# A change to a kernel

A Trainium2 kernel in Tile. Each change is traced through the code before it is run; then its result is given, and at the end why.

## The inputs

From the reference program:

~~~python
D_MODEL = 1024
BATCH = 1
SEQ = 1024
DEPTH = 1
GRID_W = 64
CTX_LEN = 256
D_POOL = 1024
POOL_GROUPS = 4
POOL_WINDOWS = (2, 4, 8, 16)
POOL_GW = D_POOL // POOL_GROUPS
D_LRU = 1024
LRU_BLOCKS = 8
LRU_BW = D_LRU // LRU_BLOCKS
LRU_CONV_W = 4
LRU_C = 8.0
D_FF = 3 * D_MODEL
FFN_CONV_W = 3
N_MOD = 6
EPS = 1e-6
D_IN = D_POOL + 2 * D_LRU + 2 * D_MODEL
SPLITS = (D_POOL, D_POOL + D_LRU, D_POOL + 2 * D_LRU, D_POOL + 2 * D_LRU + D_MODEL)
kernel_name = 'hybrid_pool_rglru_convffn_dit_block'
_drawn_inputs = setup_inputs
def setup_inputs(seed: int = 0) -> dict:
    key = jax.random.key(seed)
    ks = jax.random.split(key, 32)
    f32 = jnp.float32
    def nrm(k, shape, scale):
        return jax.random.normal(k, shape, f32) * scale
    p_lam = jax.random.uniform(ks[19], (DEPTH, 2, D_LRU), f32, 0.9, 0.999)
    return {
        'x': nrm(ks[0], (BATCH, SEQ, D_MODEL), 1.0),
        'c': nrm(ks[1], (BATCH, D_MODEL), 1.0),
        'ctx': nrm(ks[2], (BATCH, CTX_LEN, D_MODEL), 1.0),
        'c_ctx': nrm(ks[3], (D_MODEL,), 1.0),
        'w_mod': nrm(ks[4], (DEPTH, D_MODEL, N_MOD * D_MODEL), D_MODEL ** -0.5),
        'b_mod': nrm(ks[5], (DEPTH, N_MOD * D_MODEL), 0.01),
        'g_pre_mix': 1.0 + nrm(ks[6], (DEPTH, D_MODEL), 0.05),
        'g_post_mix': 1.0 + nrm(ks[7], (DEPTH, D_MODEL), 0.05),
        'g_pre_ffn': 1.0 + nrm(ks[8], (DEPTH, D_MODEL), 0.05),
        'g_post_ffn': 1.0 + nrm(ks[9], (DEPTH, D_MODEL), 0.05),
        'w_in': nrm(ks[10], (DEPTH, D_MODEL, D_IN), D_MODEL ** -0.5),
        'pool_w': nrm(ks[11], (DEPTH, POOL_GROUPS, POOL_GW, POOL_GW), POOL_GW ** -0.5),
        'pool_scale': 1.0 + nrm(ks[12], (DEPTH, D_POOL), 0.1),
        'lru_conv_w': nrm(ks[13], (DEPTH, LRU_CONV_W, D_LRU), LRU_CONV_W ** -0.5),
        'lru_conv_b': nrm(ks[14], (DEPTH, D_LRU), 0.01),
        'lru_wa': nrm(ks[15], (DEPTH, 2, LRU_BLOCKS, LRU_BW, LRU_BW), LRU_BW ** -0.5),
        'lru_ba': nrm(ks[16], (DEPTH, 2, D_LRU), 0.01),
        'lru_wx': nrm(ks[17], (DEPTH, 2, LRU_BLOCKS, LRU_BW, LRU_BW), LRU_BW ** -0.5),
        'lru_bx': nrm(ks[18], (DEPTH, 2, D_LRU), 0.01),
        'lru_lambda': jnp.log(p_lam) - jnp.log1p(-p_lam),
        'w_proj_pool': nrm(ks[20], (DEPTH, D_POOL, D_MODEL), D_POOL ** -0.5),
        'w_proj_lru': nrm(ks[21], (DEPTH, D_LRU, D_MODEL), D_LRU ** -0.5),
        'w_out': nrm(ks[22], (DEPTH, D_MODEL, D_MODEL), D_MODEL ** -0.5),
        'w_up': nrm(ks[23], (DEPTH, D_MODEL, 2 * D_FF), D_MODEL ** -0.5),
        'ffn_conv_w': nrm(ks[24], (DEPTH, FFN_CONV_W, FFN_CONV_W, 1, D_FF), 1.0 / FFN_CONV_W),
        'ffn_conv_b': nrm(ks[25], (DEPTH, D_FF), 0.01),
        'w_down': nrm(ks[26], (DEPTH, D_FF, D_MODEL), D_FF ** -0.5),
    }
def setup_inputs(seed=0):
    import zlib
    import numpy as np
    out = dict(_drawn_inputs(seed))
    spreads = {}
    factors = {'ctx': 22.851,
     'b_mod': 3.164,
     'lru_conv_b': 6.088,
     'lru_ba': 64.0,
     'lru_bx': 39.628,
     'ffn_conv_b': 8.0}
    for name, (base, spread) in spreads.items():
        noise = np.random.default_rng([zlib.crc32(name.encode()), seed]).standard_normal(out[name].shape)
        drawn = base * np.exp(spread * noise) if base else spread * noise
        out[name] = __import__('jax').numpy.asarray(drawn.astype(out[name].dtype))
    for name, factor in factors.items():
        out[name] = (out[name] * factor).astype(out[name].dtype)
    return out
~~~

## The kernel

This version passes the check below.

~~~python
from contextlib import ExitStack
import concourse.bass as bass
import concourse.tile as tile
from concourse import mybir
from concourse.masks import make_identity
from concourse._compat import with_exitstack
F32 = mybir.dt.float32
F32R = mybir.dt.float32r
AF = mybir.ActivationFunctionType
ALU = mybir.AluOpType
PSUM = bass.MemoryType.PSUM
D = 1024
SEQ = 1024
CTX = 256
P = 128
KT = 8
ROWS = 16
COLS = 64
NF = 24
NB = 8
WINDOWS = (2, 4, 8, 16)
EPS = 1e-6
SX = SEQ + CTX
_VEC_PARTS = [
    ("b_mod", 16), ("g_pre_mix", 8), ("pool_scale", 8), ("lru_conv_w", 32), ("lru_conv_b", 8),
    ("lru_ba", 16), ("lru_bx", 16), ("lam", 16), ("ffn_conv_w", 216), ("ffn_conv_b", 24), ("cc", 16),
]
VOFF = {}
_o = 0
for _n, _w in _VEC_PARTS:
    VOFF[_n] = _o
    _o += _w
NV = _o
@with_exitstack
def block_kernel(ctx: ExitStack, tc: tile.TileContext, x, cx, vecs, rowv, icnt, w_mod, w_in, pool_w,
                 lru_w, w_pp, w_pl, w_out, w_up, w_down, out):
    nc = tc.nc
    V, A, G, T = nc.vector, nc.scalar, nc.gpsimd, nc.tensor
    cpool = ctx.enter_context(tc.tile_pool(name="cpool", bufs=1))
    gpool = ctx.enter_context(tc.tile_pool(name="gpool", bufs=1))
    small = ctx.enter_context(tc.tile_pool(name="small", bufs=1))
    H = lambda name: gpool.tile([P, 2, KT, 2, 512], F32R, name=name, tag="H")
    vec = cpool.tile([P, NV], F32, name="vec")
    nc.sync.dma_start(vec, vecs)
    def vcol(name, i, n=1):
        return vec[:, VOFF[name] + i:VOFF[name] + i + n]
    ident = cpool.tile([P, P], F32, name="ident")
    make_identity(nc, ident)
    yl_d = tc.dram_tile([KT, P, 2, SEQ], F32R, name="yl_d")
    yp_d = tc.dram_tile([KT, P, 2, SEQ], F32R, name="yp_d")
    sg_d = tc.dram_tile([KT, P, 2, SEQ], F32, name="sg_d")
    gl_d = tc.dram_tile([KT, P, SEQ], F32, name="gl_d")
    m_d = tc.dram_tile([KT, P, 2, SEQ], F32R, name="m_d")
    x1_d = tc.dram_tile([SEQ, D], F32, name="x1_d")
    ga2_d = tc.dram_tile([1, D], F32, name="ga2_d")
    nm = [0]
    def uid(s):
        nm[0] += 1
        return f"{s}{nm[0]}"
    def f32(ap):
        return ap.bitcast(F32)
    def split(hi, lo, src):
        A.copy(hi, src)
        V.tensor_sub(lo, src, f32(hi))
    def load_w(src, n=1024, tag="whl", shape=None, bufs=3, pool=None):
        raw = gpool.tile([P, n], F32, name=uid("raw"), tag="raw", bufs=3)
        nc.sync.dma_start(raw, src)
        w = (pool or gpool).tile([P, 2, n], F32R, name=uid("whl"), tag=tag, bufs=bufs)
        split(w[:, 0, :], w[:, 1, :], raw)
        return w
    def rstd_of(ss, n):
        nb = 3 if n == 1 else 1
        ms = small.tile([P, n], F32, name=uid("ms"), tag=f"ms{n}", bufs=nb)
        V.tensor_scalar(ms, ss, 1.0 / D, EPS, op0=ALU.mult, op1=ALU.add)
        y = small.tile([P, n], F32, name=uid("rs"), tag=f"rs{n}", bufs=nb)
        A.activation(y, ms, AF.Sqrt)
        V.reciprocal(y, y)
        q = small.tile([P, n], F32, name=uid("q"), tag=f"q{n}", bufs=nb)
        V.tensor_mul(q, y, y)
        V.tensor_mul(q, q, ms)
        V.tensor_scalar(q, q, -0.5, 1.5, op0=ALU.mult, op1=ALU.add)
        V.tensor_mul(y, y, q)
        return y
    cs = cpool.tile([P, KT, 2], F32, name="cs")
    ccv = vcol("cc", 0, 16).rearrange("p (k s) -> p k s", s=2)
    S1 = cpool.tile([P, KT, 2], F32, name="S1")
    B1 = cpool.tile([P, KT, 2], F32, name="B1")
    n4 = cpool.tile([P, 16], F32, name="n4")
    p4 = cpool.tile([P, 16], F32, name="p4")
    n8 = cpool.tile([P, 16], F32, name="n8")
    hba = vcol("lru_ba", 0, 32)
    def normed_rows(src, pool, tag, bufs, xT_of, psum, ptag, pbufs, n_tok):
        tiles = []
        ss = small.tile([P, n_tok], F32, name=uid("ss"), tag=f"ss{n_tok}")
        for j in range(n_tok):
            xs = pool.tile([P, D], F32, name=uid("xs"), tag=tag, bufs=bufs)
            nc.sync.dma_start(xs, src[j * P:(j + 1) * P, :])
            junk = psum.tile([P, D], F32, name=uid("jk"), tag=ptag, bufs=pbufs)
            A.activation(junk, xs, AF.Square, accum_out=ss[:, j:j + 1])
            tiles.append(xs)
        r = rstd_of(ss, n_tok)
        for j, xs in enumerate(tiles):
            V.tensor_scalar(xs, xs, r[:, j:j + 1], None, op0=ALU.mult)
            pt = psum.tile([P, KT, P], F32, name=uid("pt"), tag=ptag, bufs=pbufs)
            for k in range(KT):
                T.transpose(pt[:, k, :], xs[:, k * P:(k + 1) * P], ident)
            xT_of(j, pt)
    hx = H("hx")
    with tc.tile_pool(name="z0", bufs=1, reuse_waits="tile") as zp, \
            tc.tile_pool(name="z0p", bufs=1, space=PSUM, reuse_waits="tile") as pp:
        sg = small.tile([P, 16], F32, name="sgc", tag="t16")
        A.activation(sg, vcol("cc", 0, 16), AF.Sigmoid)
        V.tensor_mul(cs, ccv, sg.rearrange("p (k s) -> p k s", s=2))
        csr = zp.tile([P, 2, KT, 2], F32R, name="csr", tag="csr")
        split(csr[:, 0], csr[:, 1], cs)
        lam = vcol("lam", 0, 16)
        tt = lambda s: small.tile([P, 16], F32, name=uid(s), tag=s, bufs=1)
        e = tt("sp_e")
        V.tensor_scalar(e, lam, -1.0, None, op0=ALU.mult)
        V.tensor_tensor(e, e, lam, op=ALU.min)
        A.activation(e, e, AF.Exp)
        u1 = tt("sp_u")
        V.tensor_scalar(u1, e, 1.0, None, op0=ALU.add)
        l1 = tt("sp_l")
        A.activation(l1, u1, AF.Ln)
        V.tensor_scalar(u1, u1, -1.0, None, op0=ALU.add)
        eq = tt("sp_q")
        V.tensor_scalar(eq, u1, 0.0, None, op0=ALU.is_equal)
        V.tensor_add(u1, u1, eq)
        V.reciprocal(u1, u1)
        V.tensor_mul(l1, l1, u1)
        V.tensor_add(l1, l1, eq)
        V.tensor_mul(l1, l1, e)
        V.tensor_scalar(u1, lam, -1.0, 0.0, op0=ALU.mult, op1=ALU.max)
        V.tensor_add(l1, l1, u1)
        V.tensor_scalar(p4, l1, 4.0, None, op0=ALU.mult)
        V.tensor_scalar(n4, l1, -4.0, None, op0=ALU.mult)
        V.tensor_scalar(n8, l1, -8.0, None, op0=ALU.mult)
        V.tensor_scalar(hba, hba, 0.5, None, op0=ALU.mult)
        xT = [zp.tile([P, KT, 512], F32, name=f"xT{h}", tag=f"xT{h}") for h in range(2)]
        def put(h):
            def f(j, pt):
                A.copy(xT[h][:, :, j * P:(j + 1) * P], pt)
            return f
        normed_rows(x[0:512, :], zp, "xs", 4, put(0), pp, "pt", 1, 4)
        mp = pp.tile([2, 4, 512], F32, name="mp", tag="mp")
        for k in range(KT):
            for jj in range(2):
                wm = zp.tile([P, 1024], F32, name=uid("wm"), tag="wm", bufs=4)
                nc.sync.dma_start(wm, w_mod[k * P:(k + 1) * P, jj * 1024:(jj + 1) * 1024])
                wmr = zp.tile([P, 2, 1024], F32R, name=uid("wmr"), tag="wmr", bufs=3)
                split(wmr[:, 0, :], wmr[:, 1, :], wm)
                for i, (ci, wi) in enumerate(((0, 0), (0, 1), (1, 0))):
                    for j in range(2):
                        T.matmul(mp[:, 2 * jj + j, :], csr[:, ci, k, :], wmr[:, wi, j * 512:(j + 1) * 512],
                                 start=(k == 0 and i == 0), stop=(k == KT - 1 and i == 2))
        msb = zp.tile([2, 4, 512], F32, name="msb", tag="msb")
        A.copy(msb[:, 0:2, :], mp[:, 0:2, :])
        V.tensor_copy(msb[:, 2:4, :], mp[:, 2:4, :])
        mt = pp.tile([P, 16, 2], F32, name="mt", tag="mt")
        msf = msb.rearrange("p a b -> p (a b)")
        for j in range(16):
            T.transpose(mt[:, j, :], msf[:, j * P:(j + 1) * P], ident[0:2, 0:2])
        bm = vcol("b_mod", 0, 16)
        V.tensor_add(B1, mt[:, 0:8, :], bm[:, 0:8].unsqueeze(2).to_broadcast([P, 8, 2]))
        sc = small.tile([P, KT, 2], F32, name="sc", tag="scv")
        V.tensor_add(sc, mt[:, 8:16, :], bm[:, 8:16].unsqueeze(2).to_broadcast([P, 8, 2]))
        V.scalar_tensor_tensor(S1, sc, 1.0, vcol("g_pre_mix", 0, 8).unsqueeze(2).to_broadcast([P, 8, 2]),
                               op0=ALU.add, op1=ALU.mult)
        def modulate(dst_hi, dst_lo, src, k, which):
            A.activation(dst_hi, src, AF.Identity, scale=S1[:, k, which:which + 1], bias=B1[:, k, which:which + 1])
            V.tensor_scalar(src, src, S1[:, k, which:which + 1], B1[:, k, which:which + 1],
                            op0=ALU.mult, op1=ALU.add)
            V.tensor_sub(dst_lo, src, f32(dst_hi))
        for k in range(KT):
            modulate(hx[:, 0, k, 0, :], hx[:, 0, k, 1, :], xT[0][:, k, :], k, 0)
        normed_rows(x[512:1024, :], zp, "xs", 4, put(1), pp, "pt", 1, 4)
        for k in range(KT):
            modulate(hx[:, 1, k, 0, :], hx[:, 1, k, 1, :], xT[1][:, k, :], k, 0)
    def unit_mm(ps, w, act, n_act=2, extra=None):
        wv = w.rearrange("p h (k c) -> p h k c", c=P)
        for k in range(KT):
            for i, (wi, ai) in enumerate(((0, 0), (0, 1), (1, 0))):
                st, sp = (k == 0 and i == 0), (k == KT - 1 and i == 2)
                for h in range(n_act):
                    T.matmul(ps[:, h * 512:(h + 1) * 512], wv[:, wi, k, :], act(h, k, ai), start=st, stop=sp)
                if extra is not None:
                    T.matmul(extra[0], wv[:, wi, k, :], extra[1](k, ai), start=st, stop=sp)
    hx_act = lambda h, k, i: hx[:, h, k, i, :]
    with tc.tile_pool(name="z1", bufs=1, reuse_waits="tile") as zp, \
            tc.tile_pool(name="z1p", bufs=2, space=PSUM, reuse_waits="tile") as pp:
        def gate_unit(which, c):
            w = load_w(w_in[24 + 8 * which + c])
            ps = pp.tile([P, SEQ], F32, name=uid("pg"), tag="pu")
            unit_mm(ps, w, hx_act)
            s = zp.tile([P, SEQ], F32, name=uid("sg"), tag="sg", bufs=2)
            A.activation(s, ps, AF.Tanh, scale=0.5)
            G.dma_start(sg_d[c, :, which, :], s)
        for g in (3, 2, 1, 0):
            w = WINDOWS[g]
            inv = gpool.tile([P, SEQ], F32, name=uid("inv"), tag="raw", bufs=3)
            nc.sync.dma_start(inv, icnt[g:g + 1, :].to_broadcast([P, SEQ]))
            pw = load_w(pool_w[g], 512, tag="pw", bufs=2, pool=zp).rearrange("p h (o k c) -> p h o k c", o=2, k=2)
            ds = []
            for ci in range(2):
                c = 2 * g + ci
                wt = load_w(w_in[c])
                ps = pp.tile([P, SEQ], F32, name=uid("pu"), tag="pu")
                unit_mm(ps, wt, hx_act)
                pr = w // 2
                nr = ROWS + w - 1
                up = zp.tile([P, nr, COLS], F32, name=uid("up"), tag="up", bufs=2)
                G.memset(up[:, 0:pr, :], 0.0)
                if nr > pr + ROWS:
                    G.memset(up[:, pr + ROWS:nr, :], 0.0)
                A.copy(up[:, pr:pr + ROWS, :], ps.rearrange("p (r w) -> p r w", w=COLS))
                ncl = COLS + w - 1
                q = zp.tile([P, ROWS, ncl], F32, name=uid("q"), tag="q", bufs=2)
                G.memset(q[:, :, 0:pr], 0.0)
                if ncl > pr + COLS:
                    G.memset(q[:, :, pr + COLS:ncl], 0.0)
                xa = zp.tile([P, 2048], F32, name=uid("xa"), tag="xa", bufs=2)
                cur, n, step = up, nr, 1
                while step < w:
                    n -= step
                    if 2 * step == w:
                        dst = q[:, :, pr:pr + COLS]
                    else:
                        dst = xa[:, 0:n * COLS].rearrange("p (r w) -> p r w", w=COLS)
                    V.tensor_add(dst, cur[:, 0:n, :], cur[:, step:step + n, :])
                    cur, step = dst, 2 * step
                n, step = ncl, 1
                xv = xa[:, 0:SEQ].rearrange("p (r w) -> p r w", w=COLS)
                while step < w:
                    n -= step
                    dst = xv if 2 * step == w else q[:, :, 0:n]
                    V.tensor_add(dst, q[:, :, 0:n], q[:, :, step:step + n])
                    step *= 2
                V.tensor_mul(xa[:, 0:SEQ], xa[:, 0:SEQ], inv)
                V.tensor_sub(xv, xv, up[:, pr:pr + ROWS, :])
                d = zp.tile([P, 2, SEQ], F32R, name=uid("d"), tag="d", bufs=3)
                split(d[:, 0, :], d[:, 1, :], xa[:, 0:SEQ])
                ds.append(d)
                wu = load_w(w_in[16 + c])
                pu = pp.tile([P, SEQ], F32, name=uid("pu"), tag="pu")
                unit_mm(pu, wu, hx_act)
                gl = zp.tile([P, SEQ], F32, name=uid("gl"), tag="sg", bufs=2)
                A.activation(gl, pu, AF.Gelu_apprx_tanh)
                G.dma_start(gl_d[c], gl)
                if g >= 2:
                    gate_unit(0, c)
            for o in range(2):
                c = 2 * g + o
                ps = pp.tile([P, SEQ], F32, name=uid("pw"), tag="py")
                for k in range(2):
                    for i, (wi, ai) in enumerate(((0, 0), (0, 1), (1, 0))):
                        for h in range(2):
                            T.matmul(ps[:, h * 512:(h + 1) * 512], pw[:, wi, o, k, :],
                                     ds[k][:, ai, h * 512:(h + 1) * 512],
                                     start=(k == 0 and i == 0), stop=(k == 1 and i == 2))
                yp = zp.tile([P, 2, SEQ], F32R, name=uid("yp"), tag="yp", bufs=2)
                A.activation(yp[:, 0, :], ps, AF.Copy, scale=vcol("pool_scale", c))
                V.scalar_tensor_tensor(yp[:, 1, :], ps, vcol("pool_scale", c), f32(yp[:, 0, :]),
                                       op0=ALU.mult, op1=ALU.subtract)
                G.dma_start(yp_d[c], yp)
    with tc.tile_pool(name="z2", bufs=1, reuse_waits="tile") as zp, \
            tc.tile_pool(name="z2p", bufs=1, space=PSUM, reuse_waits="tile") as pp:
        hc = [zp.tile([P, KT, CTX], F32R, name=f"hc{i}", tag=f"hc{i}") for i in range(2)]
        xcT = zp.tile([P, KT, CTX], F32, name="xcT", tag="ylp")
        def putc(j, pt):
            A.copy(xcT[:, :, j * P:(j + 1) * P], pt)
        normed_rows(cx, zp, "sg", 2, putc, pp, "pu", 2, 2)
        for k in range(KT):
            modulate(hc[0][:, k, :], hc[1][:, k, :], xcT[:, k, :], k, 1)
        hc_act = lambda k, i: hc[i][:, k, :]
        def gate_unit(which, c):
            w = load_w(w_in[24 + 8 * which + c])
            ps = pp.tile([P, SEQ], F32, name=uid("pg"), tag="pu", bufs=2)
            unit_mm(ps, w, hx_act)
            s = zp.tile([P, SEQ], F32, name=uid("sg"), tag="sg", bufs=2)
            A.activation(s, ps, AF.Tanh, scale=0.5)
            G.dma_start(sg_d[c, :, which, :], s)
        LC = SEQ
        def lru(c):
            wt = load_w(w_in[8 + c])
            wg = load_w(lru_w[c], 512, tag="wg", bufs=1, pool=zp).rearrange("p h (m c) -> p h m c", c=P)
            ps = pp.tile([P, SEQ], F32, name=uid("pu"), tag="pu", bufs=2)
            pc = pp.tile([P, CTX], F32, name=uid("pc"), tag="pc", bufs=2)
            unit_mm(ps, wt, hx_act, extra=(pc, hc_act))
            xc = zp.tile([P, SX], F32, name=uid("xc"), tag="xc", bufs=2)
            cw = lambda j: vcol("lru_conv_w", j * 8 + c)
            for o, n, p in ((0, SEQ, ps), (LC, CTX, pc)):
                A.activation(xc[:, o:o + n], p, AF.Identity, scale=cw(2), bias=vcol("lru_conv_b", c))
                for j, s in ((0, 2), (1, 1)):
                    V.scalar_tensor_tensor(xc[:, o + s:o + n], p[:, 0:n - s], cw(j), xc[:, o + s:o + n],
                                           op0=ALU.mult, op1=ALU.add)
                V.scalar_tensor_tensor(xc[:, o:o + n - 1], p[:, 1:n], cw(3), xc[:, o:o + n - 1],
                                       op0=ALU.mult, op1=ALU.add)
            xp = zp.tile([P, 2, SX], F32R, name=uid("xp"), tag="xp", bufs=1)
            split(xp[:, 0, :], xp[:, 1, :], xc)
            gl = zp.tile([P, SEQ], F32, name=uid("gl"), tag="gl", bufs=1)
            nc.sync.dma_start(gl, gl_d[c])
            hs = []
            th2 = zp.tile([P, 2, SX], F32, name=uid("th"), tag="th", bufs=1)
            rs, is_ = [], []
            for d in range(2):
                gates = []
                for m, boff, tag in ((d, 0, "r"), (2 + d, 16, "i")):
                    pg = pp.tile([P, SEQ], F32, name=uid("pg"), tag="pg", bufs=1)
                    pgc = pp.tile([P, CTX], F32, name=uid("pc"), tag="pc", bufs=2)
                    for i, (wi, ai) in enumerate(((0, 0), (0, 1), (1, 0))):
                        for h in range(2):
                            T.matmul(pg[:, h * 512:(h + 1) * 512], wg[:, wi, m, :],
                                     xp[:, ai, h * 512:(h + 1) * 512], start=(i == 0), stop=(i == 2))
                        T.matmul(pgc, wg[:, wi, m, :], xp[:, ai, LC:SX], start=(i == 0), stop=(i == 2))
                    t = zp.tile([P, SX], F32, name=uid(tag), tag=tag, bufs=3 if tag == "i" else 2)
                    bc = hba[:, boff + d * 8 + c:boff + d * 8 + c + 1]
                    A.activation(t[:, 0:SEQ], pg, AF.Tanh, scale=0.5, bias=bc)
                    A.activation(t[:, LC:SX], pgc, AF.Tanh, scale=0.5, bias=bc)
                    gates.append(t)
                r, i_ = gates
                rs.append(r)
                is_.append(i_)
                cv = lambda t: t[:, d * 8 + c:d * 8 + c + 1]
                V.scalar_tensor_tensor(i_, i_, 1.0, xc, op0=ALU.add, op1=ALU.mult)
                th = th2[:, d, :]
                A.activation(th, r, AF.Tanh, scale=cv(p4), bias=cv(p4))
                a2 = zp.tile([P, SX], F32, name=uid("a2"), tag="a2", bufs=1)
                A.activation(a2, r, AF.Exp, scale=cv(n8), bias=cv(n8))
                A.activation(r, r, AF.Exp, scale=cv(n4), bias=cv(n4))
                V.scalar_tensor_tensor(th, a2, 1.0, th, op0=ALU.add, op1=ALU.mult)
            A.activation(th2, th2, AF.Sqrt, scale=0.25)
            for d in range(2):
                r, i_, th = rs[d], is_[d], th2[:, d, :]
                V.tensor_mul(th, th, i_)
                if d == 0:
                    V.tensor_tensor_scan(i_[:, LC:SX], r[:, LC:SX], th[:, LC:SX], 0.0, op0=ALU.mult, op1=ALU.add)
                    V.tensor_tensor_scan(i_[:, 0:SEQ], r[:, 0:SEQ], th[:, 0:SEQ], i_[:, SX - 1:SX],
                                         op0=ALU.mult, op1=ALU.add)
                else:
                    rv = lambda t, a, b: t[:, a:b][:, ::-1]
                    V.tensor_tensor_scan(rv(i_, LC, SX), rv(r, LC, SX), rv(th, LC, SX), 0.0,
                                         op0=ALU.mult, op1=ALU.add)
                    V.tensor_tensor_scan(rv(i_, 0, SEQ), rv(r, 0, SEQ), rv(th, 0, SEQ), i_[:, LC:LC + 1],
                                         op0=ALU.mult, op1=ALU.add)
                hs.append(i_)
            y = hs[0][:, 0:SEQ]
            V.tensor_add(y, y, hs[1][:, 0:SEQ])
            V.tensor_mul(y, y, gl)
            yl = zp.tile([P, 2, SEQ], F32R, name=uid("yl"), tag="ylp")
            split(yl[:, 0, :], yl[:, 1, :], y)
            G.dma_start(yl_d[c], yl)
        gq = [(0, c) for c in range(4)] + [(1, c) for c in range(KT)]
        for c in range(KT):
            lru(c)
            for _ in range(2 if c % 4 != 3 and c > 0 else 1):
                if len(gq) > 2:
                    gate_unit(*gq.pop(0))
        for q in gq:
            gate_unit(*q)
    hy = H("hy")
    pq = ctx.enter_context(tc.tile_pool(name="pq", bufs=1, space=PSUM, reuse_waits="tile"))
    def pbank(tag, shape=None):
        return pq.tile(shape or [P, D], F32, name=uid("p" + tag), tag=tag, bufs=2 if tag == "b" else 1)
    with tc.tile_pool(name="pj", bufs=1, reuse_waits="tile") as zp:
        yps = []
        for c in range(KT):
            t = zp.tile([P, 2, SEQ], F32R, name=uid("yps"), tag="big", bufs=8)
            G.dma_start(t, yp_d[c])
            yps.append(t)
        for c in range(KT):
            for i in range(2):
                G.dma_start(hy[:, :, c, i, :], yl_d[c, :, i, :].rearrange("p (h t) -> p h t", h=2))
        sgs, mps = {}, {}
        def pp_unit(c):
            s = zp.tile([P, 2, SEQ], F32, name=uid("sgp"), tag="sgp", bufs=2)
            nc.sync.dma_start(s, sg_d[c])
            w = load_w(w_pp[c])
            ps = pbank("cd"[c % 2])
            unit_mm(ps, w, lambda h, k, i: yps[k][:, i, h * 512:(h + 1) * 512])
            V.scalar_tensor_tensor(s[:, 0, :], s[:, 0, :], 1.0, ps, op0=ALU.add, op1=ALU.mult)
            sgs[c] = s
        def pl_unit(c):
            s = sgs.pop(c)
            w = load_w(w_pl[c])
            ps = pbank("b")
            unit_mm(ps, w, lambda h, k, i: hy[:, h, k, i, :])
            V.scalar_tensor_tensor(s[:, 1, :], s[:, 1, :], 1.0, ps, op0=ALU.add, op1=ALU.mult)
            V.tensor_add(s[:, 0, :], s[:, 0, :], s[:, 1, :])
            mh = zp.tile([P, SEQ], F32R, name=uid("mh"), tag="mq", bufs=2)
            ml = zp.tile([P, SEQ], F32R, name=uid("ml"), tag="mq", bufs=2)
            A.activation(mh, s[:, 0, :], AF.Copy, scale=0.5)
            V.scalar_tensor_tensor(ml, s[:, 0, :], 0.5, f32(mh), op0=ALU.mult, op1=ALU.subtract)
            G.dma_start(m_d[c, :, 0, :], mh)
            G.dma_start(m_d[c, :, 1, :], ml)
            return mh, ml
        ones = cpool.tile([P, P], F32, name="ones")
        G.memset(ones, 1.0)
        acc = [zp.tile([P, D], F32, name=f"macc{j}", tag=f"macc{j}") for j in range(4)]
        def mod_part(k):
            for j in range(4):
                raw = gpool.tile([P, D], F32, name=uid("rawm"), tag="raw", bufs=3)
                nc.sync.dma_start(raw, w_mod[k * P:(k + 1) * P, (2 + j) * D:(3 + j) * D])
                if k == 0:
                    V.tensor_scalar(acc[j], raw, cs[:, k, 0:1], None, op0=ALU.mult)
                else:
                    V.scalar_tensor_tensor(acc[j], raw, cs[:, k, 0:1], acc[j], op0=ALU.mult, op1=ALU.add)
        for c in range(4):
            pp_unit(c)
        for c in range(KT):
            m_last = pl_unit(c)
            if c + 4 < KT:
                pp_unit(c + 4)
            mod_part(c)
        def row_bc(i):
            t = gpool.tile([P, D], F32, name=uid("rowb"), tag="raw", bufs=3)
            nc.sync.dma_start(t, rowv[i:i + 1, :].to_broadcast([P, D]))
            return t
        for j in range(4):
            ps = pbank("cd"[j % 2])
            for h in range(2):
                T.matmul(ps[:, h * 512:(h + 1) * 512], ones, acc[j][:, h * 512:(h + 1) * 512],
                         start=True, stop=True)
            V.tensor_add(acc[j], ps, row_bc(j))
            if j == 0:
                V.tensor_mul(acc[j], acc[j], row_bc(4))
            elif j == 2:
                V.scalar_tensor_tensor(acc[j], acc[j], 1.0, row_bc(5), op0=ALU.add, op1=ALU.mult)
            elif j == 3:
                V.tensor_mul(acc[j], acc[j], row_bc(6))
                G.dma_start(ga2_d, acc[j][0:1, :])
        ga1g, B2, S2 = acc[0], acc[1], acc[2]
        wo = []
        for k in range(KT):
            wo.append(load_w(w_out[k * P:(k + 1) * P, :], tag="big", bufs=8, pool=zp))
        h2 = H("h2")
        for t in range(8):
            mh = zp.tile([P, 2, KT, P], F32R, name=uid("mH"), tag="sgp", bufs=2)
            nl = KT - 1 if t < 2 else KT
            for i in range(2):
                G.dma_start(mh[:, i, 0:nl, :], m_d[0:nl, :, i, t * P:(t + 1) * P].rearrange("c p s -> p c s"))
                if t < 2:
                    V.tensor_copy(mh[:, i, nl, :], f32(m_last[i][:, t * P:(t + 1) * P]))
            ps = pbank("b")
            for k in range(KT):
                for i, (ai, wi) in enumerate(((0, 0), (0, 1), (1, 0))):
                    for h in range(2):
                        T.matmul(ps[:, h * 512:(h + 1) * 512], mh[:, ai, k, :], wo[k][:, wi, h * 512:(h + 1) * 512],
                                 start=(k == 0 and i == 0), stop=(k == KT - 1 and i == 2))
            xr = gpool.tile([P, D], F32, name=uid("xr"), tag="raw", bufs=3)
            nc.sync.dma_start(xr, x[t * P:(t + 1) * P, :])
            xo = zp.tile([P, D], F32, name=uid("xo"), tag="mq", bufs=2)
            ss = small.tile([P, 1], F32, name=uid("ss"), tag="ss1", bufs=3)
            A.activation(xo, ps, AF.Square, accum_out=ss)
            r = rstd_of(ss, 1)
            V.scalar_tensor_tensor(xo, ps, r[:, 0:1], ga1g, op0=ALU.mult, op1=ALU.mult)
            V.tensor_add(xr, xr, xo)
            G.dma_start(x1_d[t * P:(t + 1) * P, :], xr)
            ss = small.tile([P, 1], F32, name=uid("ss"), tag="ss1", bufs=3)
            A.activation(xo, xr, AF.Square, accum_out=ss)
            r = rstd_of(ss, 1)
            V.scalar_tensor_tensor(xo, xr, r[:, 0:1], S2, op0=ALU.mult, op1=ALU.mult)
            V.tensor_add(xo, xo, B2)
            pt = pbank("c", [P, KT, P])
            for k in range(KT):
                T.transpose(pt[:, k, :], xo[:, k * P:(k + 1) * P], ident)
            hs_, o = t // 4, (t % 4) * P
            A.copy(h2[:, hs_, :, 0, o:o + P], pt)
            V.tensor_sub(h2[:, hs_, :, 1, o:o + P], pt, f32(h2[:, hs_, :, 0, o:o + P]))
    with tc.tile_pool(name="ff", bufs=1, reuse_waits="tile") as zp:
        facc = [zp.tile([P, D], F32, name=f"facc{t}", tag=f"facc{t}") for t in range(8)]
        gu = {}
        def up_unit(f):
            wgt = load_w(w_up[f])
            pg = pbank("b" if f == 0 else "c")
            wu = load_w(w_up[NF + f])
            pu = pbank("d")
            act = lambda h, k, i: h2[:, h, k, i, :]
            def half(ps, w, h):
                wv = w.rearrange("p h (k c) -> p h k c", c=P)
                for k in range(KT):
                    for i, (wi, ai) in enumerate(((0, 0), (0, 1), (1, 0))):
                        T.matmul(ps[:, h * 512:(h + 1) * 512], wv[:, wi, k, :], act(h, k, ai),
                                 start=(k == 0 and i == 0), stop=(k == KT - 1 and i == 2))
            if f == 0:
                half(pg, wgt, 0)
                half(pu, wu, 0)
                half(pg, wgt, 1)
                half(pu, wu, 1)
            else:
                unit_mm(pg, wgt, act)
                unit_mm(pu, wu, act)
            gc = zp.tile([P, 2, SEQ], F32, name=uid("gc"), tag="gc", bufs=3)
            cw = lambda i, j: vcol("ffn_conv_w", (i * 3 + j) * NF + f)
            A.copy(gc[:, 0, :], pg)
            A.activation(gc[:, 1, :], pg, AF.Identity, scale=cw(1, 1), bias=vcol("ffn_conv_b", f))
            gv = gc[:, 0, :].rearrange("p (r w) -> p r w", w=COLS)
            cv = gc[:, 1, :].rearrange("p (r w) -> p r w", w=COLS)
            for i in range(3):
                for j in range(3):
                    if i == 1 and j == 1:
                        continue
                    dr, dc = i - 1, j - 1
                    r0, r1 = max(0, -dr), ROWS - max(0, dr)
                    c0, c1 = max(0, -dc), COLS - max(0, dc)
                    o = cv[:, r0:r1, c0:c1]
                    V.scalar_tensor_tensor(o, gv[:, r0 + dr:r1 + dr, c0 + dc:c1 + dc], cw(i, j), o,
                                           op0=ALU.mult, op1=ALU.add)
            A.activation(gc[:, 0, :], gc[:, 1, :], AF.Gelu_apprx_tanh)
            V.tensor_mul(gc[:, 1, :], gc[:, 0, :], pu)
            g2 = zp.tile([P, 2, SEQ], F32R, name=uid("gu"), tag="gu", bufs=4)
            split(g2[:, 0, :], g2[:, 1, :], gc[:, 1, :])
            gu[f] = g2
        def down(fs):
            ws = [load_w(w_down[f * P:(f + 1) * P, :], tag="wd", bufs=2, pool=zp) for f in fs]
            first, last = fs[0] == 0, fs[-1] == NF - 1
            ga = None
            if last:
                ga = zp.tile([P, D], F32, name="ga2g", tag="gc", bufs=3)
                nc.sync.dma_start(ga, ga2_d.to_broadcast([P, D]))
            for t in range(8):
                ps = pbank("b")
                n = 3 * len(fs)
                for q, f in enumerate(fs):
                    for i, (ai, wi) in enumerate(((0, 0), (0, 1), (1, 0))):
                        for h in range(2):
                            T.matmul(ps[:, h * 512:(h + 1) * 512], gu[f][:, ai, t * P:(t + 1) * P],
                                     ws[q][:, wi, h * 512:(h + 1) * 512],
                                     start=(q == 0 and i == 0), stop=(q * 3 + i == n - 1))
                if first:
                    A.copy(facc[t], ps)
                    continue
                V.tensor_add(facc[t], facc[t], ps)
                if last:
                    xr = gpool.tile([P, D], F32, name=uid("xr"), tag="raw", bufs=3)
                    nc.sync.dma_start(xr, x1_d[t * P:(t + 1) * P, :])
                    ss = small.tile([P, 1], F32, name=uid("ss"), tag="ss1", bufs=3)
                    jk = zp.tile([P, D], F32, name=uid("jk"), tag="gc", bufs=3)
                    A.activation(jk, facc[t], AF.Square, accum_out=ss)
                    r = rstd_of(ss, 1)
                    V.scalar_tensor_tensor(facc[t], facc[t], r[:, 0:1], ga, op0=ALU.mult, op1=ALU.mult)
                    (V if t in (1, 3, 5, 7) else G).tensor_add(xr, xr, facc[t])
                    nc.sync.dma_start(out[t * P:(t + 1) * P, :], xr)
        for f in range(NF):
            up_unit(f)
            if f % 2 == 1 and f >= 3:
                down((f - 3, f - 2))
        down((NF - 2, NF - 1))
_ORDER = ["x", "cx", "vecs", "rowv", "icnt", "w_mod", "w_in", "pool_w", "lru_w", "w_pp", "w_pl",
          "w_out", "w_up", "w_down"]
def _layout(inputs):
    import numpy as np
    a = {k: np.asarray(v) for k, v in inputs.items()}
    def units(w):
        n = w.shape[1] // P
        return np.ascontiguousarray(w.reshape(KT, P, n, P).transpose(2, 1, 0, 3).reshape(n, P, KT * P))
    def cols(v):
        v = v.reshape(-1, P)
        return v.T
    parts = {
        "b_mod": cols(a["b_mod"][0][:2 * D]),
        "g_pre_mix": cols(a["g_pre_mix"][0]),
        "pool_scale": cols(a["pool_scale"][0]),
        "lru_conv_w": cols(a["lru_conv_w"][0]),
        "lru_conv_b": cols(a["lru_conv_b"][0]),
        "lru_ba": cols(a["lru_ba"][0]),
        "lru_bx": cols(a["lru_bx"][0]),
        "lam": cols(a["lru_lambda"][0]),
        "ffn_conv_w": cols(a["ffn_conv_w"][0]),
        "ffn_conv_b": cols(a["ffn_conv_b"][0]),
        "cc": np.stack([a["c"][0].reshape(KT, P), a["c_ctx"].reshape(KT, P)], axis=2).transpose(1, 0, 2).reshape(P, 16),
    }
    vecs = np.ascontiguousarray(np.concatenate([parts[n] for n, _ in _VEC_PARTS], axis=1))
    rowv = np.ascontiguousarray(np.stack(
        [a["b_mod"][0][(2 + j) * D:(3 + j) * D] for j in range(4)]
        + [a["g_post_mix"][0], a["g_pre_ffn"][0], a["g_post_ffn"][0]]))
    icnt = np.zeros((4, SEQ), np.float32)
    for g, w in enumerate(WINDOWS):
        def cnt(n):
            p = np.arange(n)
            return np.clip(p + w - w // 2, 0, n) - np.clip(p - w // 2, 0, n)
        icnt[g] = (1.0 / (cnt(ROWS)[:, None] * cnt(COLS)[None, :])).reshape(-1).astype(np.float32)
    pw = a["pool_w"][0].reshape(4, 2, P, 2, P).transpose(0, 2, 3, 1, 4).reshape(4, P, 512)
    wa, wx = a["lru_wa"][0], a["lru_wx"][0]
    lw = np.stack([wa[0], wa[1], wx[0], wx[1]], axis=2).reshape(NB, P, 512)
    return {
        "x": np.ascontiguousarray(a["x"][0]), "cx": np.ascontiguousarray(a["ctx"][0]),
        "vecs": vecs, "rowv": rowv, "icnt": icnt,
        "w_mod": np.ascontiguousarray(a["w_mod"][0]), "w_in": units(a["w_in"][0]),
        "pool_w": np.ascontiguousarray(pw), "lru_w": np.ascontiguousarray(lw),
        "w_pp": units(a["w_proj_pool"][0]), "w_pl": units(a["w_proj_lru"][0]),
        "w_out": np.ascontiguousarray(a["w_out"][0]), "w_up": units(a["w_up"][0]),
        "w_down": np.ascontiguousarray(a["w_down"][0]),
    }
def kernel(**inputs):
    import numpy as np
    import concourse.bacc as _bacc
    from concourse.bass_utils import run_bass_kernel_spmd as _run
    nc = _bacc.Bacc("TRN2", target_bir_lowering=False, num_devices=1)
    data = _layout(inputs)
    arrays, args = {}, []
    for name in _ORDER:
        arr = data[name]
        arrays[f"in_{name}_dram"] = arr
        args.append(nc.dram_tensor(f"in_{name}_dram", arr.shape, mybir.dt.from_np(arr.dtype), kind="ExternalInput").ap())
    args.append(nc.dram_tensor("out_0_dram", (SEQ, D), F32, kind="ExternalOutput").ap())
    with tile.TileContext(nc) as tc:
        block_kernel(tc, *args)
    r = _run(nc, [arrays], core_ids=[0])
    return np.asarray(r.results[0]["out_0_dram"]).reshape(1, SEQ, D)
~~~

## The check

Each version is built for the chip and then run in the instruction-level simulator with its race detector on. The run must end, and the outputs must be finite and agree with the reference within bounds. A version can fail by a data race, a semaphore race, a deadlock, NaN or inf, wrong values, a read of memory that it has not written, or a refusal by the build. The simulator fills memory that was never written with NaN and refuses most reads of bytes that still belong to an earlier tile. Tile gives a tile its slot at its first write; tiles of one tag take their slots in the order in which the code first writes them, while other ready work may be reordered; a deadlock over slots is found when the kernel is built.

## Change 1, to the kernel above

~~~diff
--- before.py
+++ after.py
@@ -106,6 +106,9 @@
                 T.transpose(pt[:, k, :], xs[:, k * P:(k + 1) * P], ident)
             xT_of(j, pt)
     hx = H("hx")
+    zctx = tc.tile_pool(name="zc", bufs=1, reuse_waits="tile")
+    zc = zctx.__enter__()
+    hc = [zc.tile([P, KT, CTX], F32R, name=f"hc{i}", tag=f"hc{i}") for i in range(2)]
     with tc.tile_pool(name="z0", bufs=1, reuse_waits="tile") as zp, \
             tc.tile_pool(name="z0p", bufs=1, space=PSUM, reuse_waits="tile") as pp:
         sg = small.tile([P, 16], F32, name="sgc", tag="t16")
@@ -146,9 +149,9 @@
         mp = pp.tile([2, 4, 512], F32, name="mp", tag="mp")
         for k in range(KT):
             for jj in range(2):
-                wm = zp.tile([P, 1024], F32, name=uid("wm"), tag="wm", bufs=4)
+                wm = zp.tile([P, 1024], F32, name=uid("wm"), tag="wm", bufs=3)
                 nc.sync.dma_start(wm, w_mod[k * P:(k + 1) * P, jj * 1024:(jj + 1) * 1024])
-                wmr = zp.tile([P, 2, 1024], F32R, name=uid("wmr"), tag="wmr", bufs=3)
+                wmr = zp.tile([P, 2, 1024], F32R, name=uid("wmr"), tag="wmr", bufs=2)
                 split(wmr[:, 0, :], wmr[:, 1, :], wm)
                 for i, (ci, wi) in enumerate(((0, 0), (0, 1), (1, 0))):
                     for j in range(2):
@@ -177,8 +180,21 @@
         normed_rows(x[512:1024, :], zp, "xs", 4, put(1), pp, "pt", 1, 4)
         for k in range(KT):
             modulate(hx[:, 1, k, 0, :], hx[:, 1, k, 1, :], xT[1][:, k, :], k, 0)
-    def unit_mm(ps, w, act, n_act=2, extra=None):
+        xcT = zp.tile([P, KT, CTX], F32, name="xcT", tag="msb")
+        def putc(j, pt):
+            A.copy(xcT[:, :, j * P:(j + 1) * P], pt[:, :, :])
+        normed_rows(cx, zp, "xs", 4, putc, pp, "pt", 1, 2)
+        for k in range(KT):
+            modulate(hc[0][:, k, :], hc[1][:, k, :], xcT[:, k, :], k, 1)
+    def unit_mm(ps, w, act, n_act=2, extra=None, half_outer=False):
         wv = w.rearrange("p h (k c) -> p h k c", c=P)
+        if half_outer:
+            for h in range(n_act):
+                for k in range(KT):
+                    for i, (wi, ai) in enumerate(((0, 0), (0, 1), (1, 0))):
+                        T.matmul(ps[:, h * 512:(h + 1) * 512], wv[:, wi, k, :], act(h, k, ai),
+                                 start=(k == 0 and i == 0), stop=(k == KT - 1 and i == 2))
+            return
         for k in range(KT):
             for i, (wi, ai) in enumerate(((0, 0), (0, 1), (1, 0))):
                 st, sp = (k == 0 and i == 0), (k == KT - 1 and i == 2)
@@ -188,12 +204,13 @@
                     T.matmul(extra[0], wv[:, wi, k, :], extra[1](k, ai), start=st, stop=sp)
     hx_act = lambda h, k, i: hx[:, h, k, i, :]
     with tc.tile_pool(name="z1", bufs=1, reuse_waits="tile") as zp, \
-            tc.tile_pool(name="z1p", bufs=2, space=PSUM, reuse_waits="tile") as pp:
+            tc.tile_pool(name="z1p", bufs=3, space=PSUM, reuse_waits="tile") as pp:
+        n_unit = [0]
         def gate_unit(which, c):
             w = load_w(w_in[24 + 8 * which + c])
             ps = pp.tile([P, SEQ], F32, name=uid("pg"), tag="pu")
             unit_mm(ps, w, hx_act)
-            s = zp.tile([P, SEQ], F32, name=uid("sg"), tag="sg", bufs=2)
+            s = zp.tile([P, SEQ], F32, name=uid("sg"), tag="sg", bufs=3)
             A.activation(s, ps, AF.Tanh, scale=0.5)
             G.dma_start(sg_d[c, :, which, :], s)
         for g in (3, 2, 1, 0):
@@ -206,7 +223,8 @@
                 c = 2 * g + ci
                 wt = load_w(w_in[c])
                 ps = pp.tile([P, SEQ], F32, name=uid("pu"), tag="pu")
-                unit_mm(ps, wt, hx_act)
+                n_unit[0] += 1
+                unit_mm(ps, wt, hx_act, half_outer=n_unit[0] <= 2)
                 pr = w // 2
                 nr = ROWS + w - 1
                 up = zp.tile([P, nr, COLS], F32, name=uid("up"), tag="up", bufs=2)
@@ -238,40 +256,33 @@
                     step *= 2
                 V.tensor_mul(xa[:, 0:SEQ], xa[:, 0:SEQ], inv)
                 V.tensor_sub(xv, xv, up[:, pr:pr + ROWS, :])
-                d = zp.tile([P, 2, SEQ], F32R, name=uid("d"), tag="d", bufs=3)
+                d = zp.tile([P, 2, SEQ], F32R, name=uid("d"), tag="d", bufs=2)
                 split(d[:, 0, :], d[:, 1, :], xa[:, 0:SEQ])
                 ds.append(d)
                 wu = load_w(w_in[16 + c])
                 pu = pp.tile([P, SEQ], F32, name=uid("pu"), tag="pu")
-                unit_mm(pu, wu, hx_act)
-                gl = zp.tile([P, SEQ], F32, name=uid("gl"), tag="sg", bufs=2)
+                unit_mm(pu, wu, hx_act, half_outer=n_unit[0] <= 2)
+                gl = zp.tile([P, SEQ], F32, name=uid("gl"), tag="sg", bufs=3)
                 A.activation(gl, pu, AF.Gelu_apprx_tanh)
                 G.dma_start(gl_d[c], gl)
                 if g >= 2:
                     gate_unit(0, c)
             for o in range(2):
                 c = 2 * g + o
-                ps = pp.tile([P, SEQ], F32, name=uid("pw"), tag="py")
+                ps = pp.tile([P, SEQ], F32, name=uid("pw"), tag="py", bufs=1)
                 for k in range(2):
                     for i, (wi, ai) in enumerate(((0, 0), (0, 1), (1, 0))):
                         for h in range(2):
                             T.matmul(ps[:, h * 512:(h + 1) * 512], pw[:, wi, o, k, :],
                                      ds[k][:, ai, h * 512:(h + 1) * 512],
                                      start=(k == 0 and i == 0), stop=(k == 1 and i == 2))
-                yp = zp.tile([P, 2, SEQ], F32R, name=uid("yp"), tag="yp", bufs=2)
+                yp = zp.tile([P, 2, SEQ], F32R, name=uid("yp"), tag="yp", bufs=1)
                 A.activation(yp[:, 0, :], ps, AF.Copy, scale=vcol("pool_scale", c))
                 V.scalar_tensor_tensor(yp[:, 1, :], ps, vcol("pool_scale", c), f32(yp[:, 0, :]),
                                        op0=ALU.mult, op1=ALU.subtract)
                 G.dma_start(yp_d[c], yp)
     with tc.tile_pool(name="z2", bufs=1, reuse_waits="tile") as zp, \
             tc.tile_pool(name="z2p", bufs=1, space=PSUM, reuse_waits="tile") as pp:
-        hc = [zp.tile([P, KT, CTX], F32R, name=f"hc{i}", tag=f"hc{i}") for i in range(2)]
-        xcT = zp.tile([P, KT, CTX], F32, name="xcT", tag="ylp")
-        def putc(j, pt):
-            A.copy(xcT[:, :, j * P:(j + 1) * P], pt)
-        normed_rows(cx, zp, "sg", 2, putc, pp, "pu", 2, 2)
-        for k in range(KT):
-            modulate(hc[0][:, k, :], hc[1][:, k, :], xcT[:, k, :], k, 1)
         hc_act = lambda k, i: hc[i][:, k, :]
         def gate_unit(which, c):
             w = load_w(w_in[24 + 8 * which + c])
@@ -354,10 +365,11 @@
         for c in range(KT):
             lru(c)
             for _ in range(2 if c % 4 != 3 and c > 0 else 1):
-                if len(gq) > 2:
+                if len(gq) > 4:
                     gate_unit(*gq.pop(0))
         for q in gq:
             gate_unit(*q)
+    zctx.__exit__(None, None, None)
     hy = H("hy")
     pq = ctx.enter_context(tc.tile_pool(name="pq", bufs=1, space=PSUM, reuse_waits="tile"))
     def pbank(tag, shape=None):
@@ -405,19 +417,12 @@
                     V.tensor_scalar(acc[j], raw, cs[:, k, 0:1], None, op0=ALU.mult)
                 else:
                     V.scalar_tensor_tensor(acc[j], raw, cs[:, k, 0:1], acc[j], op0=ALU.mult, op1=ALU.add)
-        for c in range(4):
-            pp_unit(c)
-        for c in range(KT):
-            m_last = pl_unit(c)
-            if c + 4 < KT:
-                pp_unit(c + 4)
-            mod_part(c)
         def row_bc(i):
             t = gpool.tile([P, D], F32, name=uid("rowb"), tag="raw", bufs=3)
             nc.sync.dma_start(t, rowv[i:i + 1, :].to_broadcast([P, D]))
             return t
-        for j in range(4):
-            ps = pbank("cd"[j % 2])
+        def mod_row(j):
+            ps = pbank("b")
             for h in range(2):
                 T.matmul(ps[:, h * 512:(h + 1) * 512], ones, acc[j][:, h * 512:(h + 1) * 512],
                          start=True, stop=True)
@@ -429,10 +434,22 @@
             elif j == 3:
                 V.tensor_mul(acc[j], acc[j], row_bc(6))
                 G.dma_start(ga2_d, acc[j][0:1, :])
+        wo = []
+        for c in range(4):
+            pp_unit(c)
+        for c in range(KT):
+            m_last = pl_unit(c)
+            if c < 4:
+                mod_part(2 * c)
+                pp_unit(c + 4)
+                mod_part(2 * c + 1)
+            elif c == 4:
+                for j in range(4):
+                    mod_row(j)
+            if c >= 4 and c < 6:
+                for k in range(4 * c - 16, 4 * c - 12):
+                    wo.append(load_w(w_out[k * P:(k + 1) * P, :], tag="big", bufs=8, pool=zp))
         ga1g, B2, S2 = acc[0], acc[1], acc[2]
-        wo = []
-        for k in range(KT):
-            wo.append(load_w(w_out[k * P:(k + 1) * P, :], tag="big", bufs=8, pool=zp))
         h2 = H("h2")
         for t in range(8):
             mh = zp.tile([P, 2, KT, P], F32R, name=uid("mH"), tag="sgp", bufs=2)
@@ -518,6 +535,15 @@
             if last:
                 ga = zp.tile([P, D], F32, name="ga2g", tag="gc", bufs=3)
                 nc.sync.dma_start(ga, ga2_d.to_broadcast([P, D]))
+                xrs = []
+                for q in range(3):
+                    t2 = gpool.tile([P, 2, D], F32, name=uid("xr"), tag="whl", bufs=3)
+                    nc.sync.dma_start(t2, x1_d[2 * q * P:2 * (q + 1) * P, :].rearrange("(a p) d -> p a d", p=P))
+                    xrs += [t2[:, 0, :], t2[:, 1, :]]
+                for t in (6, 7):
+                    t1 = gpool.tile([P, D], F32, name=uid("xr"), tag="raw", bufs=3)
+                    nc.sync.dma_start(t1, x1_d[t * P:(t + 1) * P, :])
+                    xrs.append(t1)
             for t in range(8):
                 ps = pbank("b")
                 n = 3 * len(fs)
@@ -532,14 +558,13 @@
                     continue
                 V.tensor_add(facc[t], facc[t], ps)
                 if last:
-                    xr = gpool.tile([P, D], F32, name=uid("xr"), tag="raw", bufs=3)
-                    nc.sync.dma_start(xr, x1_d[t * P:(t + 1) * P, :])
+                    xr = xrs[t]
                     ss = small.tile([P, 1], F32, name=uid("ss"), tag="ss1", bufs=3)
                     jk = zp.tile([P, D], F32, name=uid("jk"), tag="gc", bufs=3)
                     A.activation(jk, facc[t], AF.Square, accum_out=ss)
                     r = rstd_of(ss, 1)
                     V.scalar_tensor_tensor(facc[t], facc[t], r[:, 0:1], ga, op0=ALU.mult, op1=ALU.mult)
-                    (V if t in (1, 3, 5, 7) else G).tensor_add(xr, xr, facc[t])
+                    (V if t == 7 else G).tensor_add(xr, xr, facc[t])
                     nc.sync.dma_start(out[t * P:(t + 1) * P, :], xr)
         for f in range(NF):
             up_unit(f)
~~~

### Trace

1. Hunks in order.
 - A pool `zc` is entered by hand before `z0`; it holds `hc0` and `hc1`, each [128,8,256] F32R, 8192 B per partition.
 - `wm` goes 4→3 bufs and `wmr` 3→2.
 - The context work (`xcT`, `putc`, `normed_rows(cx…)`, `modulate(…,1)`) moves from `z2` to the end of `z0`. Its tags become `msb`, `xs` and `pt`.
 - `unit_mm` gains `half_outer`.
 - `z1p` default bufs goes 2→3, `py` 1, `sg` 3, `d` 2, `yp` 1.
 - `len(gq) > 2` becomes `> 4`; `zc` is exited after `z2`.
 - `mod_part` runs two per trip; the row work becomes `mod_row` on PSUM tag `b`; `wo` loads move to c=4 and 5.
 - The last `down` preloads `x1_d` into tags `whl` and `raw`; more final adds go to GpSimd.

2. SBUF sum, with margins near 5 KiB.
 - `gpool`: H 65536 + raw 12288 + whl 24576 = 102400.
 - `cpool`: vec 376·4 = 1504, ident 512, six 64 B tiles 384, ones 512 = 2912.
 - `small`, padded to 32 B: about 1024. Fixed total 106336.
 - `z0`: csr 128, xT 32768, xs 16384, wm 12288, wmr 16384, msb 8192 = 86144; with `zc` 16384 it is 102528.
 - `z1`: sg 12288, pw 8192, up 15872, q 10112, xa 16384, d 16384, yp 8192 = 87424; with `zc` 103808.
 - `z2`: 102400 before, with `hc` inside; now 86016 + 16384 = 102400.
 - `pj` is untouched: big 65536, sgp 16384, mq 8192, macc 16384 = 106496, and that already fits. The limit, about 208 KiB per the Trainium skill's SBUF page, leaves about 106,500. The largest changed phase, 103808, is below both numbers.

3. PSUM banks. `z0p`: pt 2 + mp 4 + mt 1 = 7; the context work reuses `pt`. `z1p`: pu 3·2 + py 1·2 = 8. The `py` call carries `bufs=1`, so the new default of 3 does not reach it. `pq`: b 4, c 2, d 2 = 8, opened after `z2p` closes.

4. Does the moved context code read anything not yet written? `S1` and `B1` columns for `which=1` come from `V.add(B1, mt[:, 0:8, :]…)` and `V.scalar_tensor_tensor(S1, …)`, both earlier in `z0` and covering both last-dim entries. (The first is spelled `V.tensor_add` in the code.) `xcT` is filled by j=0 (columns 0..127) and j=1 (128..255), then read whole. `msb` shares its slot; its last readers are the 16 transposes into `mt`, all before, so `xcT` obtains the slot. Shapes: msb 4·512·4 = 8192 B, xcT 8·256·4 = 8192 B. `hc` is written for k=0..7, both parts, and read in `lru` through `hc_act`, whose closure names the outer list.

5. Lifetime of `zc`. It is entered before `z0`, and `z0`, `z1` and `z2` each open and close above it; its exit follows `z2`'s, so nesting is last-in first-out. `pj` then takes the bytes of `hc`; the last `hc` readers are the `extra` matmuls of `lru(7)`. Those are accesses of tiles Tile tracks, so the release orders the reuse.

6. `half_outer`. With h outermost, h=0 fills columns 0..511 (one 2 KiB bank) with 24 matmuls, `start` only at k=0,i=0; h=1 fills the next bank. One accumulation group is open per bank, so no `first_mm` clears another group's bits. `n_unit` is 1 and 2 for c=6 and 7; the later units take the old order.

7. Fewer `d` and `yp` slots: can the group loop lock? In g=3, `ds` holds both slots. In g=2 the first `split` needs a slot freed by the g=3 `py` matmuls for o=0 and 1. Those need `pw`, `ds` and the one `py` slot. o=1's `py` waits for o=0's Activation and Vector reads, which wait for the `yp` slot, freed by the previous `G.dma_start(yp_d…)`. None of that chain waits on g=2's `d`. The chain ends at the DMA.

8. `gq` starts with 12 units. Pops: c=0 one (11), c=1 two (9), c=2 two (7), c=3 one (6), c=4 two (4), then none. The trailing loop runs the last four. Every `sg_d` half is still written: which=0 c=4..7 in `z1` for g≥2, the rest here.

9. The `pj` reorder. `sgp` has 2 slots while `pp_unit(0..3)` create four `s` tiles, so slot waits matter. s2 needs pl0, s3 needs pl1, s4 pl2, s5 pl3, s6 pl4, s7 pl5.
 - The `whl` order is pp0..3, pl0, pp4, pl1, pp5, pl2, pp6, pl3, pp7, pl4, the same as before the change.
 - Question: `wo[0..3]` now come before pl5's weights in `raw` order, and need `big` slots from `yps`. Can those slots wait on pl5? `yps` are freed by pp7's matmuls. These need PSUM `d`, freed by pp5's `scalar_tensor_tensor`, which needs s5, freed by pl3. pp6's matmuls need `c`, freed by pp4 with s4, freed by pl2. pp7's own `s`, which does wait on pl5, is used only after the matmuls. So the slots free without pl5, and there is no cycle.
 - Trip c=5 loads k=4..7, completing eight `wo` before the t loop.

10. `mod_part` gets 0,1 at c=0, 2,3 at c=1, 6,7 at c=3. `mod_row` at c=4 therefore sees a finished `acc`. Its four `b` tiles sit between pl4 and pl5; each is freed by `V.tensor_add(acc[j], ps, row_bc(j))`, which needs one raw slot. The j=0, 2 and 3 extra row takes a second of three. `ones` is written before. `ga1g`, `B2`, `S2` are bound after.

11. The final preload. q=0 loads rows 0..255, with a as the 128-row half, so xrs[0], xrs[1] are tiles t=0,1; q=2 gives 4,5; `raw` gives 6,7. The DRAM side carries the rearrangement; the SBUF side keeps partitions in dim 0. t2 is 8192 B, equal to the `whl` slot. All three slots are held by weights of the last up units until their matmuls end, and those are earlier; no later `load_w` follows. Two of three `raw` slots are held, with the `ws` raws earlier. x1 rows were written by `G.dma_start(x1_d…)` on a tracked DRAM tile. The adds on halves of t2 touch disjoint bytes.

12. GpSimd now adds for t=0..6: operands `xr` and `facc[t]` are SBUF fp32, none in PSUM, each core on its own partitions. `facc[t]` comes from Vector and that dependency is tracked.

13. Weighing: space, banks, lifetimes and slot cycles all close. The riskiest new access is the early `wo` write into `yps` slots; it is closed by pp7's matmuls depending on s5 and pl3 only. The next is the pool `zc` spanning three phases, closed by `zctx.__exit__` coming after `z2`. The forecast is a pass.

Verdict before the run: it passes the check (chance of passing: 88 in 100).

### Result

The version passed the check.

## Why change 1 passed

A near version deadlocked:

~~~text
DeadlockException: Deadlock detected!
Tile pd559_5064 (needed by I-5065, InstMatmult from kernel.py::427) is waiting for a slot of tag 'd' of pool 'pq' (bufs=1); all of that tag's slots are held by pd546_4931.
Tile sgp543_4924 (needed by I-4925, InstDMACopy from kernel.py::389) is waiting for a slot of tag 'sgp' of pool 'pj' (bufs=2); all of that tag's slots are held by sgp509_4638, sgp526_4781.
Tile raw567_5089 (needed by I-5090, InstDMACopy from kernel.py::67) is waiting for a slot of tag 'raw' of pool 'gpool' (bufs=3); all of that tag's slots are held by rowb560_5067, rowb565_5082, rowb566_5085.
[cut]
~~~

From that version to this one:

~~~diff
--- before.py
+++ after.py
@@ -423,5 +423,5 @@
             return t
         def mod_row(j):
-            ps = pbank("cd"[j % 2])
+            ps = pbank("b")
             for h in range(2):
                 T.matmul(ps[:, h * 512:(h + 1) * 512], ones, acc[j][:, h * 512:(h + 1) * 512],
~~~

The place nearest to breaking is `mod_row`, now run at c=4 while `pp_unit(7)`, issued at c=3, is unfinished. `ps = pbank("b")` keeps it right: tag `b` is also used by `pl_unit`, and pl4's tile frees without pl5, so every `mod_row` tile gets a slot and `V.tensor_add(acc[j], ps, row_bc(j))` releases its row.

The near version took `"cd"[j % 2]`, and its message gives the cycle. `pd559` (likely `mod_row(1)`) waits for `d`, held by `pd546` (likely pp7). That tile is read by pp7's `V.scalar_tensor_tensor`, which needs its `sgp543` load; both `sgp` slots are held by `sgp509` and `sgp526`, likely s5 and s6. s5 is freed only by pl5. pl5's weights need a `raw` slot behind `raw567`, likely the first `wo` load, and all three are held by `rowb560`, `rowb565`, `rowb566`: likely `row_bc(1)`, `row_bc(3)` and `row_bc(6)`, for the j=1 and j=3 rows waiting on `d`.

The rule comes from the check's text and the message: tiles of one tag are first written in code order, and a full tag waits. In the kernel before change 1, the same `"cd"[j % 2]` came after all eight `pl_unit` calls, which protected it.

The trace in hindsight. The forecast was right. Step 10 decided it: four `b` tiles between pl4 and pl5, each freed by the `tensor_add`, with two of three `raw` slots used per row at most. Step 9 supplies the `sgp` chain (s7 needs pl5) that would have closed a cycle on tag `d`. Neither step joins the two: the tag change from `"cd"[j % 2]` to `"b"` is never tested as the thing that avoids pp7's held `d` tile, and the weighing names the `wo` write instead. One phrase is false: step 2's "margins near 5 KiB". By its own numbers `z1` leaves only about 2,700 B and `pj` next to nothing of the about 106,500 B; its sums and its conclusion hold. The recount agrees: 103808 B in `z1` and 106496 B in `pj`, against about 106,500 B, and 12 `gq` units falling to 4. The result settles the doubts over space, slots and the early `wo` loads; a chip run is not run.

To carry over. When work is moved earlier between units that share single-slot tags, follow each new tile's tag to its current holder and ask whether that holder's release needs a later unit that queues behind the moved work for another tag.
